# A change to a kernel

A Trainium2 kernel in raw Bass. Each change is traced through the code before it is run; then its result is given, and at the end why.

## The inputs

From the reference program:

~~~python
D_MODEL = 1024
BATCH = 1
SEQ = 512
DEPTH = 2
CHUNK = 64
N_MIXERS = 2
EPS = 1e-6
A_HEADS = 16
A_KV_HEADS = 4
A_GROUP = A_HEADS // A_KV_HEADS
A_HEAD_DIM = 64
A_WINDOW = 128
A_WIN_CHUNKS = A_WINDOW // CHUNK
A_BAND = A_WIN_CHUNKS * CHUNK
A_QKV_DIM = (A_HEADS + 2 * A_KV_HEADS) * A_HEAD_DIM
REL_BUCKETS = 32
REL_MAX_DIST = 128
B_HEADS = 4
B_KEY_DIM = D_MODEL // 2
B_VAL_DIM = D_MODEL
B_HK = B_KEY_DIM // B_HEADS
B_HV = B_VAL_DIM // B_HEADS
B_GATE_RANK = 16
B_GATE_NORM = 16.0
B_IN_DIM = 2 * B_KEY_DIM + 2 * B_VAL_DIM + B_GATE_RANK
D_FF = 2816
CONV_W = 3
N_A_LAYERS = (DEPTH + 1) // 2
N_B_LAYERS = DEPTH // 2
NEG = -1e30
kernel_name = "hybrid_swa_sink_gla_convffn"
_drawn_inputs = setup_inputs
def setup_inputs(seed: int = 0) -> dict:
    key = jax.random.key(seed)
    ks = jax.random.split(key, 20)
    f32 = jnp.float32
    nrm = lambda k, shape, scale: jax.random.normal(k, shape, f32) * scale
    return {
        "x": nrm(ks[0], (BATCH, SEQ, D_MODEL), 1.0),
        "mix_norm": 1.0 + nrm(ks[1], (DEPTH, D_MODEL), 0.05),
        "ffn_norm": 1.0 + nrm(ks[2], (DEPTH, D_MODEL), 0.05),
        "final_norm": 1.0 + nrm(ks[3], (D_MODEL,), 0.05),
        "rel_bias": nrm(ks[4], (REL_BUCKETS, A_HEADS), 0.5),
        "a_w_qkv": nrm(ks[5], (N_A_LAYERS, D_MODEL, A_QKV_DIM), D_MODEL ** -0.5),
        "a_sinks": nrm(ks[6], (N_A_LAYERS, A_HEADS), 0.5),
        "a_w_o": nrm(ks[7], (N_A_LAYERS, A_HEADS * A_HEAD_DIM, D_MODEL), (A_HEADS * A_HEAD_DIM) ** -0.5),
        "b_w_in": nrm(ks[8], (N_B_LAYERS, D_MODEL, B_IN_DIM), D_MODEL ** -0.5),
        "b_w_gate": nrm(ks[9], (N_B_LAYERS, B_GATE_RANK, B_KEY_DIM), B_GATE_RANK ** -0.5),
        "b_gate_bias": nrm(ks[10], (N_B_LAYERS, B_KEY_DIM), 0.1),
        "b_norm": 1.0 + nrm(ks[11], (N_B_LAYERS, B_HV), 0.05),
        "b_w_o": nrm(ks[12], (N_B_LAYERS, B_VAL_DIM, D_MODEL), B_VAL_DIM ** -0.5),
        "f_w_up": nrm(ks[13], (DEPTH, D_MODEL, 2 * D_FF), D_MODEL ** -0.5),
        "f_conv_w": nrm(ks[14], (DEPTH, CONV_W, D_FF), CONV_W ** -0.5),
        "f_conv_b": nrm(ks[15], (DEPTH, D_FF), 0.02),
        "f_w_down": nrm(ks[16], (DEPTH, D_FF, D_MODEL), D_FF ** -0.5),
    }
def setup_inputs(seed=0):
    import zlib
    import numpy as np
    out = dict(_drawn_inputs(seed))
    spreads = {}
    factors = {'a_sinks': 8.0, 'f_conv_b': 3.413}
    for name, (base, spread) in spreads.items():
        noise = np.random.default_rng([zlib.crc32(name.encode()), seed]).standard_normal(out[name].shape)
        drawn = base * np.exp(spread * noise) if base else spread * noise
        out[name] = __import__('jax').numpy.asarray(drawn.astype(out[name].dtype))
    for name, factor in factors.items():
        out[name] = (out[name] * factor).astype(out[name].dtype)
    return out
~~~

## The kernel

This version passes the check below. Parts that the changes do not touch are left out, as marked.

~~~python
from contextlib import ExitStack
import numpy as np
import concourse.bass as bass
from concourse import mybir
F32, F32R, U32 = mybir.dt.float32, mybir.dt.float32r, mybir.dt.uint32
ALU, ACT, AX = mybir.AluOpType, mybir.ActivationFunctionType, mybir.AxisListType
P = 128
T = 512
D = 1024
KT_D = D // P
FF = 2816
FT = FF // P
# ... lines 13 to 24 left out
SLOTS = 4
# ... lines 26 to 33 left out
A_K, A_V, A_Q, A_O = 0, 2, 4, 12
UP0 = 20
B_V, B_Q, B_K, B_G, B_O = 64, 72, 76, 80, 88
UP1 = 96
UP = (UP0, UP1)
# ... lines 39 to 51 left out
B4, B5, B6, B7 = 4, 5, 6, 7
SETS = ((4, 5, 6), (7, 0, 1))
def trunk(nc, xT, gains, w_qkv, sinks, rel_bias, w_o, w_bin, w_ga, w_gate, b_norm, w_bo, w_up, conv_w, conv_b,
          w_down0, w_down1, onehot, ident, causal, causal_pair, out, bias_rows):
    with ExitStack() as ctx:
# ... lines 57 to 72 left out
        WH, WL, WRAW = [], [], []
        for slot, at in enumerate((42, 50, 0, 8)):
# ... lines 75 to 77 left out
            WRAW.append(place(f"WRAW{slot}", [P, D], at=at + 4 * KIB))
# ... lines 79 to 156 left out
        OH = place("OH", [P, KT_D, T], F32R)
        OL = place("OL", [P, KT_D, T], F32R)
# ... lines 159 to 168 left out
        S = place("S", [P, NCH // 2, HV])
# ... lines 170 to 187 left out
        fifth = {A_O + 4: (fifth_raw_a, fifth_hi_a, fifth_lo_a), B_O + 4: (fifth_raw_b, fifth_hi_b, fifth_lo_b)}
        PS = ctx.enter_context(nc.psum_tensor("PS", [P, 8, T], F32))
        raw_landed = [sem(f"raw_landed{s}") for s in range(SLOTS)]
        hi_ready, lo_ready = sem("hi_ready"), sem("lo_ready")
        unit_done = sem("unit_done")
        unit_evac = sem("unit_evac")
        first_landed = [sem(f"first_landed{u}") for u in range(SLOTS)]
# ... lines 195 to 253 left out
        def _(sp):
            def load(u, src):
                if u >= SLOTS:
                    sp.wait_ge(unit_done, u - SLOTS + 1)
                sp.dma_start(WRAW[u % SLOTS][:], src).then_inc(raw_landed[u % SLOTS], 16)
            def load_fifth(u, src):
                sp.wait_ge(hi_ready, u - SLOTS + 1)
                sp.dma_start(fifth[u][0][:], src).then_inc(raw_landed[0], 16)
            def load_all(u0, src, first, n):
                with sp.Fori(first, n - SLOTS + 1, SLOTS) as i:
                    for s in range(SLOTS):
                        sp.wait_ge(unit_done, i + (u0 + s - SLOTS + 1))
                        sp.dma_start(WRAW[s][:], src[bass.ds(i + s, 1)].rearrange("a p c -> p (a c)"))\
                          .then_inc(raw_landed[s], 16)
            def load_down(n, name):
                sp.dma_start(DRAW[name][:, 0:down_cols(n)], quarter(n, name)).then_inc(plain[name], 16)
            def load_21(n, name):
                sp.dma_start(with_sum(n, name)[:, 0:down_cols(n)], quarter(n, "W21"))\
                    .then_inc(first_half[name, n % 4], 16)
            def load_up(layer, chunk):
                u0, n = UP[layer], 4 * (2 * layer + chunk)
                first, last = 2 * F0[chunk], 2 * (F0[chunk] + 2 * PAIRS[chunk])
                load_all(u0, w_up[layer], first + (SLOTS if chunk else 0), last - SLOTS)
                load_21(n, "Z1")
                load_21(n, "Z3")
                load_down(n, "W11")
                load_down(n, "W12")
                for j in range(last - SLOTS, last):
                    load(u0 + j, w_up[layer, j])
                for r in (1, 2):
                    sp.wait_ge(unit_done, u0 + last - SLOTS + r)
                    load_21(n + r, "Z1")
                    load_21(n + r, "Z3")
                sp.wait_ge(unit_done, u0 + last)
                load_down(n, "W22")
            def load_round(n, src, next_unit):
                r = n % 4
                if r:
                    sp.wait_ge(down_done, COUNT[n - 1, "W22"])
                    load_down(n, "W22")
                if r == 1:
                    layer, chunk = n // 8, n // 4 % 2
                    sp.wait_ge(al_last, 2 * layer + chunk + 1)
                    load_21(n + 2, "Z1")
                    load_21(n + 2, "Z3")
                if r < 3:
                    sp.wait_ge(down_done, COUNT[n, "W11"])
                    load_down(n + 1, "W11")
                    sp.wait_ge(down_done, COUNT[n, "W12"])
                    load_down(n + 1, "W12")
                if src is not None and r == 2:
                    sp.wait_ge(down_lo["Z3"], n)
                    load(next_unit, src[0])
                    sp.wait_ge(down_lo["Z3"], n + 1)
                    load(next_unit + 1, src[1])
            def load_chunk(n0, src=None, next_unit=0):
                for n in range(n0, n0 + 4):
                    load_round(n, src, next_unit)
                if src is not None:
                    sp.wait_ge(down_done, COUNT[n0 + 3, "Z3"])
                    load(next_unit + 2, src[2])
                    sp.wait_ge(down_done, COUNT[n0 + 3, "W22"])
                    load(next_unit + 3, src[3])
            def load_first(u):
                sp.dma_start(WRAW[u][:, 0:FIRST], w_qkv[u, :, 0:FIRST]).then_inc(first_landed[u], 16)
            def load_rest(u):
                sp.dma_start(WRAW[u][:, FIRST:D], w_qkv[u, :, FIRST:D]).then_inc(raw_landed[u], 16)
            sp.dma_start(X[:, 0], xT[:, 0]).then_inc(x_landed[0], 16)
            for u in range(1, SLOTS):
                load_first(u)
            sp.dma_start(X[:, 1], xT[:, 1]).then_inc(x_landed[1], 16)
            sp.dma_start(X[:, 2:4], xT[:, 2:4]).then_inc(x_landed[2], 16)
            load_rest(0)
            sp.dma_start(X[:, 4:6], xT[:, 4:6]).then_inc(x_landed[3], 16)
            sp.dma_start(X[:, 6:8], xT[:, 6:8]).then_inc(x_landed[4], 16)
            for u in range(1, SLOTS):
                load_rest(u)
            sp.wait_ge(small_set, 1)
            for dst, src in ((IDENT[:], ident), (CAUSAL[:], causal), (CAUSAL2[:], causal_pair),
                             (SINK[:], sinks), (CONVW[:], conv_w),
                             (CONVB[:], conv_b), (BNORM[:], b_norm), (WG[0:RANK, :], w_gate[0:RANK]),
                             (WG[RANK:RANK + 1, :], w_gate[RANK:RANK + 1]),
                             (WG[LO:LO + RANK, :], w_gate[0:RANK]), (WG[2 * LO:2 * LO + RANK, :], w_gate[0:RANK]),
                             (WG[3 * LO:3 * LO + RANK, :], w_gate[0:RANK]),
                             (WG[3 * LO + RANK:3 * LO + RANK + 1, :], w_gate[RANK:RANK + 1]), (GARAW[:], w_ga)):
                sp.dma_start(dst, src).then_inc(consts, 16)
            for u in range(SLOTS, A_O):
                load(u, w_qkv[u])
            for u in range(A_O, A_O + 4):
                load(u, w_o[u - A_O])
            load_fifth(A_O + 4, w_o[4])
            for u in range(A_O + 5, UP0):
                load(u, w_o[u - A_O])
            load_up(0, 0)
            load_chunk(0, w_up[0, 2 * F0[1]:], UP0 + 2 * F0[1])
            load_up(0, 1)
            load_chunk(4, w_bin, B_V)
            load_all(B_V, w_bin, SLOTS, 24)
            for u in range(B_O, B_O + 4):
                load(u, w_bo[u - B_O])
            sp.wait_ge(vtt_done, 8)
            sp.wait_ge(kd_ready, 4)
            sp.wait_ge(ku_ready, 4)
            load_fifth(B_O + 4, w_bo[4])
            for u in range(B_O + 5, UP1):
                load(u, w_bo[u - B_O])
            load_up(1, 0)
            load_chunk(8, w_up[1, 2 * F0[1]:], UP1 + 2 * F0[1])
            load_up(1, 1)
            load_chunk(12)
            first, second = slice(0, TH), slice(TH, T)
            for m0, m1 in ((0, 3), (3, 6)):
                sp.wait_ge(fin_ready, m1)
                sp.dma_start(out[:, m0:m1, first], X[:, m0:m1, first]).then_inc(out_written, 16)
            sp.wait_ge(pool_fin, 2)
            sp.dma_start(out[:, DVE_TILES:, first], X[:, DVE_TILES:, first]).then_inc(out_written, 16)
            for m0, m1 in ((0, 1), (1, 3), (3, 5), (5, 6)):
                sp.wait_ge(fin_ready, DVE_TILES + m1)
                sp.dma_start(out[:, m0:m1, second], X[:, m0:m1, second]).then_inc(out_written, 16)
            sp.wait_ge(out_written, 16 * 9)
        @block.tensor
        def _(pe):
            mm = nc.tensor.matmul
            def product(s, bank, hi, lo, kbs, wkb, start=True, stop=True, part_ready=None, wh=None, wl=None):
                wh, wl = wh or WH[s], wl or WL[s]
                last = None
                for n, kb in enumerate(kbs):
                    if part_ready is not None:
                        pe.wait_ge(part_ready[0], part_ready[1] + kb + 1)
                    c = (wkb + n) * P
                    for w, x in ((wh, hi), (wh, lo), (wl, hi)):
                        last = mm(PS[:, bank], w[:, c:c + P], x[:, kb],
                                  start=start and n == 0 and w is wh and x is hi,
                                  stop=stop and n == len(kbs) - 1 and w is wl)
                return last
            def unit(u, s, hi, lo, bank=None, banks=4, evacuated=None, **kw):
                pe.wait_ge(lo_ready, u + 1)
                if evacuated is not None:
                    pe.wait_ge(*evacuated)
                elif not isinstance(u, int) or u >= 4:
                    pe.wait_ge(unit_evac, u - banks + 1)
                product(s, s if bank is None else bank, hi, lo, range(KT_D), 0, **kw).then_inc(unit_done, 1)
            def mean_square(st):
                if st == 0:
                    pe.wait_ge(ss_ready, KT_D)
                    mm(PS[:, B4], ONES, SS[:], start=True, stop=True).then_inc(ms_done, 1)
                    return
                pe.wait_ge(ssl_ready, st)
                mm(PS[:, B4], ONESR[:], SSH[:], start=True, stop=False)
                mm(PS[:, B4], ONESR[:], SSL[:], start=False, stop=True).then_inc(ms_done, 1)
            def after_down(n, s):
                if s == 0:
                    pe.wait_ge(x_taken, COUNT[n, "W12"])
                if s == 1:
                    pe.wait_ge(x_taken, COUNT[n, "Z4"])
            def up_phase(layer, st, chunk):
                u0 = UP[layer] + 2 * F0[chunk]
                for j in range(SLOTS):
                    if chunk == 0:
# ... lines 413 to 441 left out
            def z1(n, ready=None):
                if n % 4 == 0:
                    pe.wait_ge(unit_done, chunk_end(n))
# ... lines 445 to 497 left out
            def rest(u, kbs, **kw):
                pe.wait_ge(lo_ready, u + 1)
                return product(u, u, XH, XL, kbs, kbs[0], start=False, **kw)
# ... lines 501 to 504 left out
            for kb in range(early):
                for u in range(SLOTS):
                    pe.wait_ge(first_lo, u + 1)
                    product(u, u, XH, XL, range(kb, kb + 1), kb, start=kb == 0, stop=False, part_ready=(xl_ready, 0))
            pe.wait_ge(rel_landed, 32)
            mm(PS[0:A_HEADS, B5, 0:REL], RB[0:32, :], HOT[0:32, :], start=True, stop=True).then_inc(tb_done, 1)
            rest(0, range(early, 8), part_ready=(xl_ready, 0)).then_inc(unit_done, 1)
            rest(1, range(early, 8)).then_inc(unit_done, 1)
# ... lines 513 to 515 left out
            rest(2, range(5, 8)).then_inc(unit_done, 1)
            rest(3, range(early, 8)).then_inc(unit_done, 1)
# ... lines 518 to 528 left out
            def scores(pair):
# ... lines 530 to 539 left out
                for j in range(4):
                    first = max(2 * p - 1 + j, 0) * CHUNK
                    for half in range(2):
                        rows = slice(64 * half, 64 * half + 64)
                        q, keys = QT[rows, g % 2, 2 * p + j], KT[rows, g]
                        last = mm(PS[:, B4 + half, j * P:(j + 1) * P], q, keys[:, first:first + P], start=True, stop=True)
                last.then_inc(scores_done, 1)
            def turn_probs(k):
                pe.wait_ge(p_ready, k + 1)
                if k >= 1:
                    pe.wait_ge(pt_ready, k)
                for i in range(4):
                    last = nc.tensor.transpose(PS[:, B6, i * P:(i + 1) * P], PB[:, k % 2, i], IDENT[:])
                last.then_inc(pt_done, 1)
            def values(pair):
                g = pair // 2
                pe.wait_ge(pt_ready, 2 * pair + 2)
                if pair >= 1:
                    pe.wait_ge(ol_ready, pair)
                for k in range(2):
                    p = 2 * (pair % 2) + k
                    for j in range(2):
                        c = (2 * k + j) * P
                        for half in range(2):
                            last = mm(PS[64 * half:64 * half + 64, B7, c:c + P],
                                      V[:, 1 - j if p else 0, p, g * HD:(g + 1) * HD], PT[:, k, 2 * half + j],
                                      start=True, stop=True)
                last.then_inc(pv_done, 1)
            def out_part(u, kbs, hi, lo, start, stop):
                return product(u % 4, u % 4, hi, lo, kbs, kbs[0], start=start, stop=stop)
            def between(pair, half):
                if pair < 6:
                    u = A_Q + 2 + pair
                    if half == 0:
                        pe.wait_ge(lo_ready, u + 1)
                        pe.wait_ge(unit_evac, u - 3)
                    last = out_part(u, range(4 * half, 4 * half + 4), XH, XL, half == 0, half == 1)
                    if half == 1:
                        last.then_inc(unit_done, 1)
                else:
                    u = A_O + 2 * (pair - 6) + half
                    pe.wait_ge(lo_ready, u + 1)
                    pe.wait_ge(unit_evac, u - 3)
                    pe.wait_ge(ol_ready, 4)
                    out_part(u, range(0, 4), OH, OL, True, False)
            for pair in range(8):
                between(pair, 0)
                scores(pair)
                if pair >= 2:
                    values(pair - 2)
                if pair >= 1:
                    turn_probs(2 * pair - 2)
                between(pair, 1)
                if pair >= 1:
                    turn_probs(2 * pair - 1)
            pe.wait_ge(ol_ready, 6)
            out_part(A_O, range(4, 6), OH, OL, False, False)
            values(6)
            turn_probs(14)
            out_part(A_O + 1, range(4, 6), OH, OL, False, False)
            turn_probs(15)
            out_part(A_O + 2, range(4, 6), OH, OL, False, False)
            values(7)
            out_part(A_O + 3, range(4, 6), OH, OL, False, False)
            pe.wait_ge(lo_ready, A_O + 5)
            pe.wait_ge(s_ready, 16)
            fifth_weights = dict(wh=fifth[A_O + 4][1], wl=fifth[A_O + 4][2])
            product(0, B4, OH, OL, range(0, 6), 0, stop=False, **fifth_weights)
            pe.wait_ge(ol_ready, 8)
            for u in range(A_O, A_O + 4):
                out_part(u, range(6, 8), OH, OL, False, True).then_inc(unit_done, 1)
            product(0, B4, OH, OL, range(6, 8), 6, start=False, **fifth_weights).then_inc(unit_done, 1)
            for u in range(A_O + 5, A_O + 8):
                unit(u, u % 4, OH, OL)
            up_phase(0, 1, 0)
            down_phase(0, 0)
            w22(3)
            up_phase(0, 1, 1)
            down_phase(0, 1)
            w22(7)
            def low_rank(kbs):
                for kb in kbs:
                    pe.wait_ge(xl_ready, 2 * KT_D + kb + 1)
                    for x in (XH, XL):
                        last = mm(PS[:, B5], GA[:, kb], x[:, kb], start=kb == 0 and x is XH,
                                  stop=kb == KT_D - 1 and x is XL)
                return last
            pe.wait_ge(gal_ready, 1)
            low_rank(range(0, 6))
            after_down(7, 0)
            pe.wait_ge(lo_ready, B_V + 1)
            pe.wait_ge(unit_evac, B_V - 3)
            product(0, 0, XH, XL, range(0, 6), 0, stop=False)
            low_rank(range(6, KT_D)).then_inc(ga_done, 1)
            def gate_logits(t):
                if t == 0:
                    pe.wait_ge(ga_ready, 1)
                    pe.wait_ge(wgr_ready, 2)
                if t >= 2:
                    pe.wait_ge(gk_ready, t - 1)
                mm(PS[:, B6 + t % 2], GAT[:, t * P:(t + 1) * P], WGR[:], start=True, stop=True).then_inc(z_done, 1)
            def cumulate(h):
                pe.wait_ge(gk_ready, 4)
                if h >= 2:
                    pe.wait_ge(e_ready, h - 1)
                for t in range(4):
                    last = mm(PS[:, B6 + h % 2, t * P:(t + 1) * P], GK[:, t, h * HK:(h + 1) * HK], CAUSAL[:],
                              start=True, stop=True)
                last.then_inc(cum_done, 1)
            def turn_values(j):
                pe.wait_ge(unit_evac, B_V + j + 1)
                if j == 0:
                    pe.wait_ge(std_ready, 3)
                if j == 1:
                    pe.wait_ge(ga_ready, 1)
                if j >= 2:
                    pe.wait_ge(vv_ready, j - 1)
                for t in range(4):
                    last = nc.tensor.transpose(PS[:, B4 + j % 2, t * P:(t + 1) * P],
                                               VTT[:, j % 2, t * P:(t + 1) * P], IDENT[:])
                last.then_inc(vtt_done, 1)
            for j in range(16):
                after_down(7, j)
                if j == 0:
                    pe.wait_ge(lo_ready, B_V + 1)
                    product(0, 0, XH, XL, range(6, 8), 6, start=False).then_inc(unit_done, 1)
                    mean_square(2)
                else:
                    unit(B_V + j, j % 4, XH, XL)
                if j in (3, 5):
                    gate_logits(j - 3)
                    gate_logits(j - 2)
                if j in (7, 9):
                    cumulate(j - 7)
                    cumulate(j - 6)
                if j in (3, 5, 7, 9):
                    turn_values(j - 3)
                    turn_values(j - 2)
            def head_scores(h):
# ... lines 679 to 684 left out
                for p in range(4):
                    c = slice(p * P, (p + 1) * P)
                    mm(PS[:, B4, c], EN[:, h, c], EP[:, h, c], start=True, stop=True)
                for p in range(4):
                    first, second = slice(p * P, p * P + CHUNK), slice(p * P + CHUNK, (p + 1) * P)
                    last = mm(PS[0:CHUNK, B4, second], EU[:, h, first], EP[:, h, second], start=True, stop=True)
# ... lines 691 to 719 left out
            def head_square(h):
# ... lines 721 to 723 left out
                mm(PS[:, B4], ONES, SQ[:, 0], start=True, stop=True).then_inc(hms_done, 1)
            for h in range(BH):
# ... lines 726 to 733 left out
                pe.wait_ge(lo_ready, u + 2)
                pe.wait_ge(unit_evac, u)
                product((u + 1) % 4, 1, XH, XL, range(0, 4), 0, stop=False)
                state_updates(h)
                product((u + 1) % 4, 1, XH, XL, range(4, 8), 4, start=False).then_inc(unit_done, 1)
                outputs(h)
            for u in range(B_O, B_O + 4):
                pe.wait_ge(lo_ready, u + 1)
# ... lines 742 to 755 left out
            for u in range(B_O, B_O + 4):
                pe.wait_ge(yl_ready, 8)
                out_part(u, range(6, 8), YH, YL, False, True).then_inc(unit_done, 1)
# ... lines 759 to 798 left out
        def _(act):
            A = nc.scalar.activation
            def unit_hi(u, s, landed):
                act.wait_ge(raw_landed[s], landed)
                nc.scalar.copy(WH[s][:], WRAW[s][:]).then_inc(hi_ready, 1)
            def hi_unit(u):
                if u in fifth:
                    act.wait_ge(raw_landed[0], 16 * (u // 4) + 16)
                    nc.scalar.copy(fifth[u][1][:], fifth[u][0][:]).then_inc(hi_ready, 1)
                else:
                    unit_hi(u, u % 4, 16 * (u // 4) + 16)
# ... lines 810 to 825 left out
            def std(st):
# ... lines 827 to 830 left out
                A(STD[:], PS[:, B4], ACT.Sqrt, bias=EPSC[:], scale=1.0 / D).then_inc(std_ready, 1)
# ... lines 832 to 847 left out
            def weight_hi(n, name):
# ... lines 849 to 854 left out
                if name == "Z3" and n % 4 == 0:
                    act.wait_ge(unit_done, chunk_end(n))
# ... lines 857 to 861 left out
            def up_steps(layer, chunk):
# ... lines 863 to 869 left out
                hi_unit(u0 + 3)
                gate_conv(layer, f0, 0)
                gate_silu(layer, f0, 0)
                hi_unit(u0 + 4)
# ... lines 874 to 883 left out
                hi_unit(u0 + 4 * pairs - 1)
# ... lines 885 to 901 left out
            def down_round(n, st, next_unit):
# ... lines 903 to 919 left out
                elif next_unit is not None:
                    hi_unit(next_unit)
                    hi_unit(next_unit + 1)
            def ffn(layer, st):
                u0, n = UP[layer], 8 * layer
                for j in range(2):
                    act.wait_ge(unit_evac, u0 - 1 + j)
                    x_tile(st, 6 + j)
                    if j == 0:
                        hi_unit(u0 + 2)
# ... lines 930 to 933 left out
                hi_unit(u0 + 2 * F0[1] + 2)
# ... lines 935 to 937 left out
                if layer == 0:
                    act.wait_ge(x_taken, COUNT[7, "W12"])
                    x_tile(st + 1, 6)
                    hi_unit(B_V + 2)
                    act.wait_ge(x_taken, COUNT[7, "W22"])
                    x_tile(st + 1, 7)
            act.dma_start(WRAW[0][:, 0:FIRST], w_qkv[0, :, 0:FIRST]).then_inc(first_landed[0], 16)
# ... lines 945 to 950 left out
            def first_part(u):
                act.wait_ge(first_landed[u], 16)
                nc.scalar.copy(WH[u][:, 0:FIRST], WRAW[u][:, 0:FIRST]).then_inc(first_hi, 1)
            def rest_part(u):
                act.wait_ge(raw_landed[u], 16)
                nc.scalar.copy(WH[u][:, FIRST:D], WRAW[u][:, FIRST:D]).then_inc(hi_ready, 1)
# ... lines 957 to 963 left out
            for u in range(1, SLOTS):
# ... lines 965 to 978 left out
            rest_part(3)
            x_square(0, 4)
            x_square(0, 5)
            x_square(0, 6)
            act.wait_ge(tb_done, 1)
            nc.scalar.copy(TB[0:A_HEADS, :], PS[0:A_HEADS, B5, 0:REL]).then_inc(tb_ready, 1)
            act.wait_ge(tb_ready, 1)
            act.dma_start(bias_rows.rearrange("h (q r) -> h q r", q=64),
                          TB[0:A_HEADS, :].rearrange("h (o r) -> h o r", o=1).to_broadcast([A_HEADS, 64, REL]))\
               .then_inc(rows_out, 16)
            x_square(0, 7)
            hi_unit(4)
            std(0)
            hi_unit(5)
            act.wait_ge(rows_out, 16)
            for hh in range(2):
                for half in range(2):
                    rows = slice(64 * hh, 64 * hh + 64)
                    act.dma_start(BIAS[rows, 1, :, 2 * half + 1],
                                  bass.AP(tensor=bias_rows.tensor,
                                          offset=bias_rows.offset + (2 * hh + half) * 64 * REL + 63,
                                          ap=[[REL - 1, 64], [4 * 64 * REL, KV], [1, P]])).then_inc(bias_in, 16)
            for g in range(KV):
                if g % 2 == 0:
                    act.wait_ge(unit_evac, g // 2 + 1)
                here, there = slice(64 * (g % 2), 64 * (g % 2) + 64), slice(64 - 64 * (g % 2), 128 - 64 * (g % 2))
                act.dma_start(KT[there, g], KT[here, g]).then_inc(k_dup, 16)
            hi_unit(6)
            act.wait_ge(vt_done, 1)
            for bank, tiles in ((B5, V[:, 0, 0:2]), (B6, V[:, 0, 2:4]), (B7, V[:, 1, 1:3]), (B4, V[:, 1, 3:4])):
                n = 2 if bank != B4 else 1
                nc.scalar.copy(tiles, PS[:, bank, 0:2 * P * n].rearrange("p (t f) -> p t f", t=n)).then_inc(v_copied, 1)
            hi_unit(7)
            def softmax_exp(k):
                act.wait_ge(max_ready, k + 1)
                if k >= 2:
                    act.wait_ge(pt_done, k - 1)
                for i in range(4):
                    A(PB[:, k % 2, i], SB[:, k % 2, i], ACT.Exp, bias=NM[:, k % 2, i:i + 1],
                      accum_out=SUM[:, k % 2, i:i + 1])
                A(ES[:, k % 2], SM[:, k % 2], ACT.Exp).then_inc(exp_done, 1)
            def probs_copy(k):
                act.wait_ge(pt_done, k + 1)
                if k >= 2:
                    act.wait_ge(pv_done, k // 2)
                nc.scalar.copy(PT[:, k % 2], PS[:, B6].rearrange("p (i c) -> p i c", i=4)).then_inc(pt_ready, 1)
            def o_hi(pair):
                g, tokens = pair // 2, slice(pair % 2 * TH, pair % 2 * TH + TH)
                act.wait_ge(pv_done, pair + 1)
                nc.scalar.copy(OH[:, 2 * g:2 * g + 2, tokens].rearrange("p a (x q) -> p a x q", x=4),
                               PS[:, B7].rearrange("p (x a q) -> p a x q", x=4, a=2)).then_inc(oh_ready, 1)
            for pair in range(8):
                if pair >= 2:
                    o_hi(pair - 2)
                if pair >= 1:
                    probs_copy(2 * pair - 2)
                softmax_exp(2 * pair)
                for u in ((8,), (9,), (10,), (11,), (12,), (13, 14), (15,), (16,))[pair]:
                    hi_unit(u)
                if pair >= 1:
                    probs_copy(2 * pair - 1)
                softmax_exp(2 * pair + 1)
            o_hi(6)
            probs_copy(14)
            probs_copy(15)
            o_hi(7)
            for m in range(6):
                if m == 1:
                    act.wait_ge(unit_done, A_O + 2)
                    hi_unit(A_O + 5)
                act.wait_ge(unit_evac, A_O + m + 1)
                x_tile(1, m)
                if m >= 2:
                    hi_unit(A_O + 4 + m)
            ffn(0, 1)
            std(2)
            def decays(h):
                act.wait_ge(cum_done, h + 1)
                nc.scalar.copy(EU[:, h], PS[:, B6 + h % 2]).then_inc(c_copied, 1)
                A(EP[:, h], PS[:, B6 + h % 2], ACT.Exp, scale=1.0 / GATE_NORM)
                A(EN[:, h], PS[:, B6 + h % 2], ACT.Exp, scale=-1.0 / GATE_NORM).then_inc(e_ready, 1)
                act.wait_ge(d_ready, h + 1)
                A(EU[:, h], EU[:, h], ACT.Exp, scale=1.0 / GATE_NORM)
                A(DEC[:, h], CL[:, h], ACT.Exp, scale=1.0 / GATE_NORM).then_inc(ln_ready, 1)
            def values_copy(j):
                act.wait_ge(vtt_done, j + 1)
                nc.scalar.copy(VV[:, :, j * P:(j + 1) * P], PS[:, B4 + j % 2].rearrange("p (t f) -> p t f", t=4))\
                   .then_inc(vv_ready, 1)
            def gates(t0):
                for t in (t0, t0 + 1):
                    act.wait_ge(z_done, t + 1)
                    A(GT[:, t, 0], PS[:, B6 + t % 2], ACT.Abs).then_inc(act_step, 1)
                for t in (t0, t0 + 1):
                    act.wait_ge(act_step, 3 * t0 + 2)
                    A(GT[:, t, 0], GT[:, t, 0], ACT.Exp, scale=-1.0).then_inc(act_step, 1)
                for t in (t0, t0 + 1):
                    act.wait_ge(act_step, 3 * t0 + 4)
                    A(GT[:, t, 1], GT[:, t, 0], ACT.Ln, bias=1.0).then_inc(act_step, 1)
            for j in range(16):
                hi_unit(B_V + j + 3)
                if j in (3, 5):
                    gates(j - 3)
                if j in (7, 9):
                    decays(j - 7)
                    decays(j - 6)
                if j in (3, 5, 7, 9):
                    values_copy(j - 3)
                    values_copy(j - 2)
            def head_keys(h):
                act.wait_ge(kut_done, h + 1)
                nc.scalar.copy(KUT[:], PS[:, B5].rearrange("p (i c) -> p i c", i=4)).then_inc(kut_ready, 1)
            def head_outputs(h):
                for vt, o in ((0, EN), (1, EU)):
                    act.wait_ge(o_done, 2 * h + vt + 1)
                    nc.scalar.copy(o[:, h], PS[:, 2 + vt]).then_inc(act_step, 1)
                    if h >= 1 and vt == 0:
                        act.wait_ge(hms_done, h)
                    A(SQ[:, vt], PS[:, 2 + vt], ACT.Square).then_inc(o_ready, 1)
            def head_std(h):
                act.wait_ge(hms_done, h + 1)
                if h >= 1:
                    act.wait_ge(y_ready, 2 * h)
                A(STD[:], PS[:, B4], ACT.Sqrt, bias=EPSC[:], scale=1.0 / HV).then_inc(hstd_ready, 1)
            def silu(j):
                act.wait_ge(unit_evac, B_G + j + 1)
                A(SG[:, j], SG[:, j], ACT.Silu).then_inc(sg_ready, 1)
            def head_hi(h):
                for vt in range(2):
                    act.wait_ge(y_ready, 2 * h + vt + 1)
                    nc.scalar.copy(YH[:, 2 * h + vt], (EN if vt == 0 else EU)[:, h]).then_inc(yh_ready, 1)
            for h in range(BH):
                u = B_G + 2 * h
                hi_unit(u + 3)
                if h >= 2:
                    head_hi(h - 2)
                silu(2 * h)
                head_keys(h)
                if h >= 1:
                    head_std(h - 1)
                hi_unit(u + 4)
                silu(2 * h + 1)
                head_outputs(h)
            hi_unit(B_O + 3)
# ... lines 1122 to 1124 left out
            hi_unit(B_O + 4)
            for m in range(6):
                act.wait_ge(unit_evac, B_O + m + 1)
                x_tile(3, m)
                if m >= 1:
                    hi_unit(B_O + 4 + m)
# ... lines 1131 to 1166 left out
        def _(dve):
# ... lines 1168 to 1173 left out
            def lo(u, s):
                dve.wait_ge(hi_ready, u + 1)
                tt(WL[s][:], WRAW[s][:], WH[s][:].bitcast(F32), ALU.subtract).then_inc(lo_ready, 1)
            def lo_unit(u):
                if u in fifth:
                    raw, high, low = fifth[u]
                    dve.wait_ge(hi_ready, u + 1)
                    tt(low[:], raw[:], high[:].bitcast(F32), ALU.subtract).then_inc(lo_ready, 1)
                else:
                    lo(u, u % 4)
# ... lines 1184 to 1190 left out
            def x_add(u_last, m, bank, n=1):
                tile = tile_of(m)
                dve.wait_ge(unit_done, u_last + 1)
# ... lines 1194 to 1201 left out
            def evacuate_gate(layer, m, par):
                dve.wait_ge(unit_done, UP[layer] + 2 * m + 1)
# ... lines 1204 to 1213 left out
            def values(layer, m, par):
                dve.wait_ge(unit_done, UP[layer] + 2 * m + 2)
# ... lines 1216 to 1262 left out
            def sum_z4(n):
# ... lines 1264 to 1267 left out
                else:
                    dve.wait_ge(unit_done, chunk_end(n) - 1)
# ... lines 1270 to 1292 left out
            def up_steps(layer, chunk):
# ... lines 1294 to 1307 left out
                lo_unit(u0 + 3)
                convolve(layer, f0, 0)
                values(layer, f0, 0)
                lo_unit(u0 + 4)
# ... lines 1312 to 1325 left out
                lo_unit(u0 + 4 * pairs - 1)
# ... lines 1327 to 1343 left out
            def down_rounds(n, st, next_unit):
# ... lines 1345 to 1397 left out
                if next_unit is not None and st is None:
                    lo_unit(next_unit)
                take_z3(m)
                if next_unit is not None and st is None:
                    lo_unit(next_unit + 1)
            def ffn(layer, st):
                u0, n = UP[layer], 8 * layer
                for j in range(2):
                    x_add(u0 - 2 + j, 6 + j, 2 + j)
                    if j == 0:
                        lo_unit(u0 + 1)
                    x_lo(st, 6 + j)
                square_lo(st)
                lo_unit(u0 + 2)
# ... lines 1412 to 1416 left out
                lo_unit(u0 + 2 * F0[1] + 2)
                up_steps(layer, 1)
                down_rounds(n + 4, None if layer else st + 1, None if layer else B_V)
                if layer == 0:
# ... lines 1421 to 1423 left out
                    lo_unit(B_V)
# ... lines 1425 to 1427 left out
                    lo_unit(B_V + 1)
                    lo_unit(B_V + 2)
            def first_part(u):
                dve.wait_ge(first_hi, u + 1)
                c = slice(0, FIRST)
                tt(WL[u][:, c], WRAW[u][:, c], WH[u][:, c].bitcast(F32), ALU.subtract).then_inc(first_lo, 1)
            def rest_part(u):
                dve.wait_ge(hi_ready, u + 1)
                c = slice(FIRST, D)
                tt(WL[u][:, c], WRAW[u][:, c], WH[u][:, c].bitcast(F32), ALU.subtract).then_inc(lo_ready, 1)
# ... lines 1438 to 1448 left out
            for u in range(1, SLOTS):
# ... lines 1450 to 1464 left out
            lo_unit(4)
            inverse_rms(0)
            for t in range(2):
                dve.wait_ge(unit_done, A_K + t + 1)
                for half in range(2):
                    rows = slice(64 * half, 64 * half + 64)
                    last = tt(KT[rows, 2 * t + half], PS[rows, t], R[rows], ALU.mult)
                last.then_inc(unit_evac, 1)
            for t in range(2):
                dve.wait_ge(unit_done, A_V + t + 1)
                tt(VT[:, t], PS[:, 2 + t], R[:], ALU.mult).then_inc(unit_evac, 1)
                lo_unit(5 + t)
            def queries(u):
                dve.wait_ge(unit_done, u + 1)
                by_chunk = lambda t: t.rearrange("p (c q) -> p c q", q=CHUNK)
                a = CHUNK * (u % 2)
                tt(QT[:, (u - A_Q) // 2 % 2, :, a:a + CHUNK], by_chunk(PS[:, u % 4]), by_chunk(R[:]), ALU.mult)\
                    .then_inc(unit_evac, 1)
            dve.wait_ge(consts, 16 * CONSTS)
            queries(A_Q)
            lo_unit(7)
            queries(A_Q + 1)
            def softmax_max(k):
                g, p = divmod(k, 4)
                if k == 0:
                    dve.wait_ge(bias_ready, 4)
                dve.wait_ge(scores_done, k // 2 + 1)
                b = k % 2
                by_head = lambda t: t.rearrange("p (h j) c -> p h (j c)", h=2)
                stt(by_head(SB[:, b]), PS[:, B4:B4 + 2, 2 * b * P:2 * (b + 1) * P], A_SCALE, by_head(BIAS[:, min(p, 1), g]),
                    ALU.mult, ALU.add).then_inc(s_ready, 1)
                dve.wait_ge(s_ready, k + 1)
                link(nc.vector.tensor_reduce(MX[:, b], SB[:, b], AX.X, ALU.max))
                sink = SINK[:, g].unsqueeze(2).to_broadcast([P, 2, 2])
                two = lambda t: t[:, b].rearrange("p (h j) -> p h j", h=2)
                link(tt(two(MX), two(MX), sink, ALU.max))
                tt(two(SM), sink, two(MX), ALU.subtract)
                ts(NM[:, b], MX[:, b], -1.0, None, ALU.mult).then_inc(max_ready, 1)
            def softmax_divide(k):
                b = k % 2
                dve.wait_ge(exp_done, k + 1)
                link(tt(RD[:, b], SUM[:, b], ES[:, b], ALU.add))
                link(nc.vector.reciprocal(RD[:, b], RD[:, b]))
                tt(PB[:, b], PB[:, b], RD[:, b].unsqueeze(2).to_broadcast([P, 4, P]), ALU.mult).then_inc(p_ready, 1)
            def o_lo(pair):
                g, tokens = pair // 2, slice(pair % 2 * TH, pair % 2 * TH + TH)
                dve.wait_ge(oh_ready, pair + 1)
                view = lambda t: t[:, 2 * g:2 * g + 2, tokens].rearrange("p a (x q) -> p a x q", x=4)
                tt(view(OL), PS[:, B7].rearrange("p (x a q) -> p a x q", x=4, a=2), view(OH).bitcast(F32),
                   ALU.subtract).then_inc(ol_ready, 1)
            for pair in range(8):
                softmax_max(2 * pair)
                softmax_max(2 * pair + 1)
                if pair >= 2:
                    o_lo(pair - 2)
                softmax_divide(2 * pair)
                if pair < 6:
                    queries(A_Q + 2 + pair)
                for u in ((8,), (9,), (10,), (11,), (12,), (13, 14), (15,), ())[pair]:
                    lo_unit(u)
                softmax_divide(2 * pair + 1)
            lo_unit(A_O + 4)
            o_lo(6)
            o_lo(7)
            for m in range(6):
                x_add(A_O + m, m, B4 if m == 4 else m % 4)
                if 1 <= m <= 4:
                    lo_unit(A_O + 4 + m)
                x_lo(1, m)
            ffn(0, 1)
            square_lo(2)
            inverse_rms(2)
            dve.wait_ge(ga_done, 1)
            dve.wait_ge(small_set, 3)
            link(tt(KS[:, 0], PS[:, B5], R[:], ALU.mult))
            for first in GA_ROWS:
                rows = slice(first, first + RANK)
                nc.vector.tensor_copy(GAT[rows, :], KS[rows, 0]).then_inc(gah_ready, 1)
            dve.wait_ge(gah_ready, 4)
            rows = slice(2 * LO, 2 * LO + RANK)
            tt(GAT[rows, :], KS[rows, 0], GAT[rows, :].bitcast(F32), ALU.subtract).then_inc(ga_ready, 1)
            def log_gates(t):
                dve.wait_ge(act_step, 3 * (t - t % 2) + t % 2 + 5)
                stt(GK[:, t], PS[:, B6 + t % 2], 0.0, GT[:, t, 1], ALU.min, ALU.subtract).then_inc(gk_ready, 1)
            def by_pair(decays):
                pairs = decays.rearrange("p (c j) -> p c j", j=2)
                return pairs[:, :, 0], pairs[:, :, 1]
            def to_last(h):
                dve.wait_ge(c_copied, h + 1)
                chunks = EU[:, h].rearrange("p (c t) -> p c t", t=CHUNK)
                link(nc.vector.tensor_copy(CL[:, h], chunks[:, :, CHUNK - 1]))
                tt(chunks, CL[:, h].unsqueeze(2).to_broadcast([P, NCH, CHUNK]), chunks, ALU.subtract).then_inc(d_ready, 1)
            for j in range(16):
                u = B_V + j
                dve.wait_ge(unit_done, u + 1)
                early = j in (2, 4, 6)
                if early:
                    lo_unit(u + 3)
                if j < 8:
                    if j >= 2:
                        dve.wait_ge(vtt_done, j - 1)
                    tt(VTT[:, j % 2], PS[:, j % 4], R[:], ALU.mult).then_inc(unit_evac, 1)
                elif j < 12:
                    h = j - 8
                    dve.wait_ge(epr_ready, h + 1)
                    stt(EP[:, h], PS[:, j % 4], B_SCALE, EP[:, h], ALU.mult, ALU.mult).then_inc(unit_evac, 1)
                else:
                    h = j - 12
                    if h >= 2:
                        dve.wait_ge(ku_ready, h - 1)
                    tt(KS[:, h % 2], PS[:, j % 4], R[:], ALU.mult).then_inc(unit_evac, 1)
                    dve.wait_ge(unit_evac, u + 1)
                    dve.wait_ge(ln_ready, h + 1)
                    tt(EN[:, h], KS[:, h % 2], EN[:, h], ALU.mult).then_inc(kd_ready, 1)
                    link(tt(DEC2[:, h], *by_pair(DEC[:, h]), ALU.mult))
                if not early:
                    lo_unit(u + 3)
                if j in (3, 5):
                    log_gates(j - 3)
                    log_gates(j - 2)
                if j in (7, 9):
                    to_last(j - 7)
                    to_last(j - 6)
            def mask(h):
                if h == 0:
                    dve.wait_ge(am_zero, 1)
                dve.wait_ge(a_done, h + 1)
                nc.vector.copy_predicated(AM[:, h % 2], CAUSAL2[:].bitcast(U32).unsqueeze(1).to_broadcast([P, 4, P]),
                                          PS[:, B4].rearrange("p (i c) -> p i c", i=4)).then_inc(am_ready, 1)
            def states(h):
                for p in range(3):
                    dve.wait_ge(u_done, 3 * h + max(p, 1) + 1)
                    u = PS[:, B6 + p // 2, (p % 2) * HV:(p % 2 + 1) * HV]
                    if p == 0:
# ... lines 1599 to 1613 left out
            for h in range(BH):
                u = B_G + 2 * h
                mask(h)
                lo_unit(u + 3)
                if h >= 2:
                    head_lo(h - 2)
                dve.wait_ge(unit_done, u + 1)
                tt(SG[:, 2 * h], PS[:, 0], R[:], ALU.mult).then_inc(unit_evac, 1)
                states(h)
                dve.wait_ge(unit_done, u + 2)
                tt(SG[:, 2 * h + 1], PS[:, 1], R[:], ALU.mult).then_inc(unit_evac, 1)
                if h == BH - 1:
                    lo_unit(u + 4)
                if h >= 1:
                    head_norm(h - 1)
                if h < BH - 1:
                    lo_unit(u + 4)
            lo_unit(B_O + 3)
# ... lines 1632 to 1634 left out
            lo_unit(B_O + 4)
            for m in range(6):
                x_add(B_O + m, m, m % 4)
                if m >= 2:
                    lo_unit(B_O + 3 + m)
# ... lines 1640 to 1806 left out
def kernel(x, mix_norm, ffn_norm, final_norm, rel_bias, a_w_qkv, a_sinks, a_w_o, b_w_in, b_w_gate, b_gate_bias,
# ... lines 1808 to 1827 left out
    arrays = {
        "xT": x[0].T.reshape(KT_D, P, T).transpose(1, 0, 2),
        "gains": _rows(np.stack([mix_norm[0], ffn_norm[0], mix_norm[1], ffn_norm[1], final_norm])),
        "w_qkv": _units(w_qkv, KT_D), "sinks": sinks, "rel_bias": rel_bias, "w_o": _units(a_w_o[0], KT_D),
# ... lines 1832 to 1847 left out
~~~

## The check

Each version is built for the chip and then run in the instruction-level simulator with its race detector on. The run must end, and the outputs must be finite and agree with the reference within bounds. A version can fail by a data race, a semaphore race, a deadlock, NaN or inf, wrong values, a read of memory that it has not written, or a refusal by the build. The simulator fills memory that was never written with NaN and refuses most reads of bytes that still belong to an earlier tile.

## Change 1, to the kernel above

~~~diff
--- before.py
+++ after.py
@@ -342,7 +342,9 @@
             for u in range(A_O, A_O + 4):
                 load(u, w_o[u - A_O])
             load_fifth(A_O + 4, w_o[4])
-            for u in range(A_O + 5, UP0):
+            sp.wait_ge(lo_ready, A_O + 2)
+            sp.dma_start(WRAW[(A_O + 5) % SLOTS][:], w_o[5]).then_inc(raw_landed[(A_O + 5) % SLOTS], 16)
+            for u in range(A_O + 6, UP0):
                 load(u, w_o[u - A_O])
             load_up(0, 0)
             load_chunk(0, w_up[0, 2 * F0[1]:], UP0 + 2 * F0[1])
~~~

### Trace

1. The diff has one hunk, on the SP queue. The call `load(A_O + 5, w_o[5])` leaves the loop. In its place come `sp.wait_ge(lo_ready, A_O + 2)` and a direct DMA into `WRAW[(A_O + 5) % SLOTS]` with an increment of `raw_landed[...]`. The loop now begins at `A_O + 6`. Touched: WRAW[1], raw_landed[1], lo_ready, and one removed wait on unit_done.

2. Numbers: A_O = 12, SLOTS = 4, so the unit is 17 and the slot is 17 % 4 = 1. The old wait was unit_done >= 17 - 4 + 1 = 14, and the new one is lo_ready >= 14. The source `w_o[5]` equals the old `w_o[u - A_O]`. Units 18 and 19 still use `load` with waits for 15 and 16. Every unit is loaded once.

3. Is WRAW[1] free at lo_ready 14? Its last tenant is unit 13. Readers are `nc.scalar.copy(WH[s][:], WRAW[s][:])` on ACT and `tt(WL[s][:], WRAW[s][:], WH[s]...)` on DVE. The printed DVE calls run in unit order: 4, 5, 6, 7, then 8 to 12, (13, 14), 15, then 16. Units 0 to 3 have their own parts, partly left out, but PE waits for counts 1 to 4 on them. Thus the fourteenth increment is unit 13's, attached to the subtraction itself. That subtraction waited for hi_ready >= 14, whose increment is on ACT's copy of unit 13. Both reads are complete before the DMA is issued.

4. Does PE read WRAW[1]? `product` reads `WH[s]` and `WL[s]` only, so the PE work on unit 13, which may still be running, does not touch the DMA's destination. The space for raw data is `at + 4 * KIB`; the placement of WL is in a left-out line, yet WL and WRAW are both operands of one full-width subtraction whose result survives for PE, and WH is likewise read beside WRAW after being written.

5. What did the removed wait protect indirectly? Once raw data for unit 17 lands, ACT may overwrite WH[1] and DVE may overwrite WL[1], while PE may still be reading them for unit 13. Its last parts, `out_part(u, range(6, 8), OH, OL, False, True)`, come only after ol_ready >= 8. ACT's queue at m == 1 reads `act.wait_ge(unit_done, A_O + 2)` and then `hi_unit(A_O + 5)`. That is unit_done >= 14, met when PE's unit 13 has incremented. WH[1] is therefore guarded by ACT itself. For WL[1], `lo_unit(17)` at m = 1 waits for hi_ready >= 18, which follows that copy. The hazard closes on both buffers.

6. Do units 18 and 19 lose anything? `hi_unit(18)` waits for raw_landed[2] >= 80, reached by a load issued after unit_done >= 15, so unit 14's reads are over. Unit 19 needs 16 in the same way. Unit 16 uses its own fifth buffers and waits on raw_landed[0], unchanged.

7. Counts on raw_landed[1]: units 1, 5, 9, 13 and 17 give 16, 32, 48, 64 and 80. `hi_unit(13)` waits for 16 * 3 + 16 = 64 and `hi_unit(17)` for 80. Could two DMAs in flight mix their increments, the danger the Trainium skill describes under "Why a DMA increments its semaphore by 16 and not by 1"? Unit 13's DMA reached its full 64 before its copy, then the subtraction, then the SP wait. Only then is unit 17's DMA issued, so the wait for 64 is past as well.

8. Deadlock: SP stops at lo_ready >= 14 after issuing `load_fifth(16)`, whose wait is hi_ready >= 13. Unit 13's lo step needs its hi step in pair 5, and that needs a load waiting for unit_done >= 10. PE reaches 10 with `between(3, 1)`, which finishes unit 9. Units 14 and 15 were already loaded earlier on SP. Nothing needed for lo 13 stands behind the new wait.

9. Operand legality: an SP DMA from DRAM to SBUF with the same shape and increment as before, using names defined in the kernel. Increments of lo_ready in this range come from DVE alone, in queue order, so the new wait has one meaning.

10. The riskiest new access is the early write of WRAW[1] while PE may still work on unit 13. It closes by lo_ready 14 behind hi_ready 14, and the consequent WH[1] overwrite closes by `act.wait_ge(unit_done, A_O + 2)`. Left-out lines could hold another user of that raw space, but none is shown. The forecast is a pass.

Verdict before the run: it passes the check (chance of passing: 94 in 100).

### Result

The version failed with a data race.

~~~text
RaceCondition: Single-core race (core 0)
READ(WL1_55) without proper synchronization with prior op WRITE(WRAW1_56) that updates raw_landed1 to 80, but this READ only waited on raw_landed1 >= 64. The prior op is SDMA packets on HWDGE queue of SP (qSPDynamicHW) engines 0,1,2,3,4,5,6,7,8,9,10,11,12,13,14,15 (#39 on engine 0).
Prior Instruction I-219 :  SP DMACopy wait:S[lo_ready]>=14 out=[dt.float32@WRAW1_56_set:[[1024, 128], [1, 1024]]] in=[dt.float32@w_o_set+655360:[[1024, 128], [1, 1024]]] queue=qSPDynamicHW mode=Copy oob_is_err=True cce_op=AluOpType.bypass single_packet=False ant_dge_precooked=True  update:S[raw_landed1]+=16
Current Instruction I-1273 :  PE Matmult out=[dt.float32@PS_set+512:[[4096, 128], [1, 512]]] in=[dt.float32r@OH_138_set:[[4096, 128], [1, 512]], dt.float32r@WL1_55_set:[[1024, 128], [1, 128]]] start_tensor_calc=False stop_tensor_calc=False tile_size=(128, 128) tile_position=(0, 0) 
~~~

## Trying a fix

A PE matmul reading WL1 (column block 0, PSUM bank 1, no start flag) overlaps SP's write of WRAW1, which takes raw_landed1 to 80; its chain covers only 64. It is unit 13's `out_part`. The two names therefore share bytes, likely an in-place subtraction, contrary to steps 3 and 4. lo_ready 14 marks WL[1] written for PE, not free, so `sp.wait_ge(lo_ready, A_O + 2)` set it off.

A repair that keeps the load in `WRAW[1]` must order it behind PE's reads. Waiting for unit_done 14 for the whole load would restore the old schedule. Blocks 0 to 5 are last read before `turn_probs(15)`, so pt_done 16 frees six blocks before unit 13 ends; the last two need unit_done 14. A separate count, first_landed[1], keeps raw_landed[1] at 80.

~~~diff
--- before.py
+++ after.py
@@ -343,6 +343,8 @@
                 load(u, w_o[u - A_O])
             load_fifth(A_O + 4, w_o[4])
-            sp.wait_ge(lo_ready, A_O + 2)
-            sp.dma_start(WRAW[(A_O + 5) % SLOTS][:], w_o[5]).then_inc(raw_landed[(A_O + 5) % SLOTS], 16)
+            sp.wait_ge(pt_done, 16)
+            sp.dma_start(WRAW[1][:, 0:6 * P], w_o[5, :, 0:6 * P]).then_inc(first_landed[1], 16)
+            sp.wait_ge(unit_done, A_O + 2)
+            sp.dma_start(WRAW[1][:, 6 * P:D], w_o[5, :, 6 * P:D]).then_inc(raw_landed[1], 16)
             for u in range(A_O + 6, UP0):
                 load(u, w_o[u - A_O])
@@ -1048,4 +1050,5 @@
                 if m == 1:
                     act.wait_ge(unit_done, A_O + 2)
+                    act.wait_ge(first_landed[1], 32)
                     hi_unit(A_O + 5)
                 act.wait_ge(unit_evac, A_O + m + 1)
~~~

Each part now lands only after PE's last read of the same WL[1] columns, and ACT waits for both parts before its copy. The sixteenth pt_done increment needs nothing queued behind SP's wait, so no deadlock appears. New risks are a left-out use of first_landed[1], which would spoil the count of 32, and an overlay of WL1 on WRAW1 that is not column for column. Both look unlikely, so a pass is expected. Chance of passing: 88 in 100.

The patched version passed the check.

The pass shows that PE's reads of WL[1] are now ordered before the part of the load that overwrites the same columns; it was not run on a chip. The patch cures the race and keeps six of eight blocks early, giving up the last two. The column-for-column overlay and a `first_landed[1]` free of other uses were guesses at left-out lines. Blocks 0 to 3 could go at pt_done 12, after `turn_probs(11)`.

## Why change 1 failed

A refill must follow the last read of its bytes under any name. The message sets a read of `WL1` against a write of `WRAW1`, so the two share bytes. Slot bases 8 apart, with `WRAW` 4 KiB above each, point the same way, though the line that places `WL` is left out. Before the change, `load` waited for `unit_done` >= 17 - 4 + 1 = 14, which follows unit 13's last matmul.

A chip can be harmed: nothing orders the DMA after PE's reads, so it can overwrite weights that PE has yet to read. The values that it would produce were not measured.

The trace in hindsight. Step 4 failed: "so the PE work on unit 13 ... does not touch the DMA's destination". It treated different names as different memory. Two operands of one subtraction need not be kept apart, because an elementwise subtract can write over its own input. The tuple `(42, 50, 0, 8)` with `at=at + 4 * KIB` should have raised the alias, as should the removed wait on `unit_done`, for a buffer that PE never reads by name.

Step 5 is false for WL[1]: it guarded the bytes only against ACT and DVE, while the new DMA itself overwrites them earlier. Step 10 repeats the error. Step 3 is right that the raw reads are complete, but its list of readers leaves out PE, so the bytes are not yet free. The counts in steps 2, 7 and 8 hold. The patched version adds a second count for unit 17 and leaves those on `raw_landed[1]` as step 7 gives them.

To carry over. When a refill of a raw buffer is made to wait for its conversion rather than for the last matmul, add up the slot's placements in bytes first. If the converted half may lie over the raw one, the wait must cover PE's last read of the bytes that the refill overwrites.
